# A change to a kernel

A Trainium2 kernel in Tile for eight cores. Each change is traced through the code before it is run; then its result is given, and at the end why.

## The inputs

From the reference program:

~~~python
D_MODEL = 2048
BATCH = 1
SEQ = 256
DEPTH = 2
GRID_W = 64
CTX_LEN = 256
N_MIXERS = 2
MIXER_MLA = 0
MIXER_FOURIER = 1
N_MLA_LAYERS = (DEPTH + 1) // 2
N_FNO_LAYERS = DEPTH // 2
N_HEADS = 16
Q_LORA = 512
KV_LORA = 512
QK_NOPE = 128
QK_ROPE = 64
V_DIM = 128
ROPE_BASE = 10000.0
Q_BLOCK = 128
SM_SCALE = (QK_NOPE + QK_ROPE) ** -0.5
FNO_GROUPS = 8
FNO_GROUP_DIM = D_MODEL // FNO_GROUPS
D_FF = 5632
CONV_W = 3
NORM_EPS = 1e-6
N_MOD = 6
kernel_name = "hybrid_mla_fnet_convffn_dit"
_drawn_inputs = setup_float32
def setup_float32(seed: int = 0) -> dict:
    key = jax.random.key(0)
    ks = jax.random.split(key, 20)
    nrm = jax.random.normal
    f32 = jnp.float32
    D = D_MODEL
    return {
        "x": nrm(ks[0], (BATCH, SEQ, D), f32),
        "c": nrm(ks[1], (BATCH, D), f32),
        "ctx": nrm(ks[2], (BATCH, CTX_LEN, D), f32),
        "c_ctx": nrm(ks[3], (D,), f32),
        "ada_w": nrm(ks[4], (DEPTH, D, N_MOD * D), f32) * D ** -0.5,
        "ada_b": nrm(ks[5], (DEPTH, N_MOD * D), f32) * 0.02,
        "norm1_g": 1.0 + 0.02 * nrm(ks[6], (DEPTH, D), f32),
        "norm2_g": 1.0 + 0.02 * nrm(ks[7], (DEPTH, D), f32),
        "mla_w_dqkv": nrm(ks[8], (N_MLA_LAYERS, D, Q_LORA + KV_LORA + QK_ROPE), f32) * D ** -0.5,
        "mla_q_norm_g": 1.0 + 0.02 * nrm(ks[9], (N_MLA_LAYERS, Q_LORA), f32),
        "mla_kv_norm_g": 1.0 + 0.02 * nrm(ks[10], (N_MLA_LAYERS, KV_LORA), f32),
        "mla_w_uq": nrm(ks[11], (N_MLA_LAYERS, Q_LORA, N_HEADS * (QK_NOPE + QK_ROPE)), f32) * Q_LORA ** -0.5,
        "mla_w_ukv": nrm(ks[12], (N_MLA_LAYERS, KV_LORA, N_HEADS * (QK_NOPE + V_DIM)), f32) * KV_LORA ** -0.5,
        "mla_w_o": nrm(ks[13], (N_MLA_LAYERS, N_HEADS * V_DIM, D), f32) * (N_HEADS * V_DIM) ** -0.5,
        "fno_w": nrm(ks[14], (N_FNO_LAYERS, D, D), f32) * D ** -0.5,
        "ffn_w_up": nrm(ks[15], (DEPTH, D, 2 * D_FF), f32) * D ** -0.5,
        "ffn_conv_w": nrm(ks[16], (DEPTH, CONV_W, 2 * D_FF), f32) * CONV_W ** -0.5,
        "ffn_conv_b": nrm(ks[17], (DEPTH, 2 * D_FF), f32) * 0.02,
        "ffn_w_down": nrm(ks[18], (DEPTH, D_FF, D), f32) * D_FF ** -0.5,
        "final_norm_g": 1.0 + 0.02 * nrm(ks[19], (D,), f32),
    }
def setup_float32(seed=0):
    import zlib
    import numpy as np
    out = dict(_drawn_inputs(seed))
    spreads = {}
    factors = {'norm1_g': 6.941,
     'norm2_g': 2.841,
     'mla_q_norm_g': 8.0,
     'mla_kv_norm_g': 8.0,
     'ffn_conv_b': 3.589,
     'final_norm_g': 2.922}
    for name, (base, spread) in spreads.items():
        noise = np.random.default_rng([zlib.crc32(name.encode()), seed]).standard_normal(out[name].shape)
        drawn = base * np.exp(spread * noise) if base else spread * noise
        out[name] = __import__('jax').numpy.asarray(drawn.astype(out[name].dtype))
    for name, factor in factors.items():
        out[name] = (out[name] * factor).astype(out[name].dtype)
    return out
def setup_inputs():
    return {k: jnp.asarray(v).astype(jnp.bfloat16) for k, v in setup_float32(0).items()}
~~~

## The kernel

This version passes the check below. Parts that the changes do not touch are left out, as marked.

~~~python
import numpy as np
import ml_dtypes
import concourse.bass as bass
import concourse.tile as tile
from concourse import mybir
BF = mybir.dt.bfloat16
F32 = mybir.dt.float32
F16 = mybir.dt.float16
ALU = mybir.AluOpType
ACTF = mybir.ActivationFunctionType
AX = mybir.AxisListType
DEP = mybir.DependencyInfo(mybir.DependencyClass.Sync, mybir.DependencyReason.DATA)
G8 = [list(range(8))]
A8 = ("core_a", "core_b", "hbm")
D = 2048
EPS = 1e-6
DFF = 5632
FF = DFF // 8
SM = 192 ** -0.5
CAP = 1100000
def input_shard_spec():
    return {
# ... lines 23 to 34 left out
def _tables():
    n = np.arange(256)
    rows, cols = n // 64, n % 64
# ... lines 38 to 49 left out
    rotT = rot.T
    ident = np.eye(128)
    early = np.concatenate([ident, rotT], 1)
    trig = np.concatenate([cos, sin], 1)
    th = 2 * np.pi * ((n[:, None] * n[None, :]) % 256) / 256.0
    C, S = np.cos(th) / 16.0, np.sin(th) / 16.0
# ... lines 56 to 60 left out
class _K:
    def __init__(self, tc, ins, outs):
        self.tc, self.nc, self.ins, self.outs = tc, tc.nc, ins, outs
        self.loads = []
        self.ncoll = 0
    def load(self, out, in_):
        i = self.nc.sync.dma_start(out=out, in_=in_)
        n = 2
        for d in out.shape:
            n *= d
        tot = n
        for prev, m in reversed(self.loads):
            tot += m
            if tot > CAP:
                self.tc.add_manual_dep(i.ins, prev.ins.name, DEP, reason="window")
                break
        self.loads.append((i, n))
        return i
    def coll(self, outs, sems):
        self.ncoll += 1
        return self.tc.collective(replica_groups=G8, shared_outs=outs, sems=sems)
    def run(self):
        tc, nc, ins = self.tc, self.nc, self.ins
        early_np, trig_np, late_np = _tables()
        early_d = nc.inline_tensor(early_np, name="early_tab")
# ... lines 86 to 88 left out
        with contextlib.ExitStack() as st:
            P = lambda name, bufs=1: st.enter_context(tc.sbuf_pool(name=name, bufs=bufs))
# ... lines 91 to 95 left out
            ET = mybir.EngineType
            with tc.manual_schedule(engines={ET.PE, ET.Activation, ET.DVE, ET.Pool, ET.SP}):
                self.body(early_d, trig_d, late_d)
    def mm(self, shape=(128, 512), dt=F32):
        return self.psp.tile(list(shape), dt, name="mm", tag="mm")
    def sm(self, shape, dt=F32):
        return self.psm.tile(list(shape), dt, name="smt", tag="smt", bufs=2)
    def rsq(self, out, in_, eps, lnk, name, shape):
        t = self.cp.tile(shape, F32, name=name)
        self.nc.scalar.activation(t[:], in_, ACTF.Ln, bias=eps)
        self.nc.scalar.activation(out[:], t[:], ACTF.Exp, scale=-0.5, bias=lnk)
    def body(self, early_d, trig_d, late_d):
        tc, nc, ins = self.tc, self.nc, self.ins
        cp, wp, tp = self.cp, self.wp, self.tp
        V, A, T, PL = nc.vector, nc.scalar, nc.tensor, nc.gpsimd
        T_ = lambda shape, dt, name, tag=None: cp.tile(list(shape), dt, name=name, tag=tag or name)
        pid = nc.sync.partition_id()
        xtok = T_([128, 2, 2, 256], BF, "xtok")
        for g, nm in ((1, "x"), (0, "ctx")):
            A.dma_start(out=xtok[:, g, :, :], in_=ins[nm].rearrange("o (s p) f -> p (o s) f", p=128))
        early = T_([128, 256], BF, "early")
        trig = T_([128, 512], F16, "trig")
        ident, rotT = early[:, 0:128], early[:, 128:256]
        cosT, sinT = trig[:, 0:256], trig[:, 256:512]
        PL.dma_start(out=early[:], in_=early_d[:, :])
        rc_ = T_([32, 128], BF, "rows_c")
        A.dma_start(out=rc_[0:16, :], in_=ins["c"].rearrange("o (k p) -> (o k) p", p=128))
        A.dma_start(out=rc_[16:32, :], in_=ins["c_ctx"].rearrange("(k p) -> k p", p=128))
        gpid = PL.partition_id()
        rows = T_([42, 128], BF, "rows")
        adab = ins["ada_b"].rearrange("l (m f) -> (l m) f", f=2048)
        for t in range(2):
            PL.dma_start(out=rows[18 + 12 * t : 30 + 12 * t, :],
                         in_=adab[:, t * 128 : t * 128 + 1920][:, bass.ds(gpid * 256, 128)])
        A.dma_start(out=rows[0:4, :], in_=ins["norm1_g"].rearrange("l (t p) -> (l t) p", p=128))
        A.dma_start(out=rows[4:8, :], in_=ins["norm2_g"].rearrange("l (t p) -> (l t) p", p=128))
        A.dma_start(out=rows[8:10, :], in_=ins["final_norm_g"].rearrange("(t p) -> t p", p=128))
        A.dma_start(out=rows[10:14, :], in_=ins["mla_q_norm_g"].rearrange("l (t p) -> (l t) p", p=128))
        A.dma_start(out=rows[14:18, :], in_=ins["mla_kv_norm_g"].rearrange("l (t p) -> (l t) p", p=128))
        pls = [wp.tile([128, 8, 192 + 64 * i], F16, name=f"pl{i}", tag=f"dnw{i}", bufs=1) for i in range(2)]
        rc1 = [wp.tile([128, 8, 192 + 64 * i], F16, name=f"rc1{i}", tag="dnw2" if i else "late", bufs=1) for i in range(2)]
        G = {}
        ada = {}
        def load_ada(l, m):
            w = wp.tile([128, 16, 256], BF, name="adaw", tag="adaw", bufs=3)
            src = ins["ada_w"][l, :, m * 2048 : (m + 1) * 2048][:, bass.ds(pid * 256, 256)]
            src = src.rearrange("(k p) n -> p k n", p=128)
            for q in range(4):
                self.load(w[:, q * 4 : q * 4 + 4, :], src[:, q * 4 : q * 4 + 4, :])
            ada[l, m] = w
        load_ada(0, 1)
        load_ada(0, 0)
        wdq = wp.tile([128, 2, 1152], BF, name="wdq")
# ... lines 149 to 152 left out
        wuq = wp.tile([128, 4, 384], BF, name="wuq")
# ... lines 154 to 157 left out
        wukv = wp.tile([128, 4, 512], BF, name="wukv")
# ... lines 159 to 161 left out
        trig_o = T_([128, 2, 32], F16, "trig_o")
        nc.sync.dma_start(out=trig[:], in_=trig_d[:, :])
        for i in range(2):
            nc.sync.dma_start(out=trig_o[:, i, :], in_=trig_d[:, i * 256 : (i + 1) * 256][:, bass.ds(pid * 32, 32)])
        def load_col(w, src):
            for q in range(4):
                self.load(w[:, q * 4 : q * 4 + 4, :], src[:, q * 4 : q * 4 + 4, :])
        load_ada(0, 2)
        load_ada(0, 4)
        wo = wp.tile([128, 16, 256], BF, name="wo", tag="wo", bufs=1)
        load_col(wo, ins["mla_w_o"].rearrange("o (t p) n -> p (o t) n", p=128))
        up, dn = {}, {}
        def load_upA(l):
            src = ins["ffn_w_up"][l]
            w = wp.tile([128, 16, 768], BF, name="upA", tag="upA", bufs=1)
            for q in range(8):
                for h in range(2):
                    s = src[q * 256 : (q + 1) * 256, h * DFF : (h + 1) * DFF][:, bass.ds(pid * FF, 384)]
                    self.load(w[:, q * 2 : q * 2 + 2, h * 384 : (h + 1) * 384], s.rearrange("(t p) n -> p t n", p=128))
            up[l, 0] = w
        def load_upB(l):
            src = ins["ffn_w_up"][l]
            w = wp.tile([128, 16, 640], BF, name="upB", tag="upB", bufs=1)
            for q in range(8):
                s = src[q * 256 : (q + 1) * 256, 0:DFF][:, bass.ds(pid * FF + 384, 320)]
                self.load(w[:, q * 2 : q * 2 + 2, 0:320], s.rearrange("(t p) n -> p t n", p=128))
                if q % 2:
                    sq = src[(q - 1) * 256 : (q + 1) * 256, DFF : 2 * DFF]
                    s = sq[:, bass.ds(pid * FF + 384, 256)]
                    self.load(w[:, q * 2 - 2 : q * 2 + 2, 384:640], s.rearrange("(t p) n -> p t n", p=128))
                    s = sq[:, bass.ds(pid * FF + 640, 64)]
                    self.load(w[:, q * 2 - 2 : q * 2 + 2, 320:384], s.rearrange("(t p) n -> p t n", p=128))
            up[l, 1] = w
        def load_dn(l):
            src = ins["ffn_w_down"][l]
            ws = []
            for jj in range(3):
                w = wp.tile([128, 2, 2048], BF, name="dnw", tag=f"dnw{jj}", bufs=1)
                for q in range(2):
                    j = jj * 2 + q
                    n = 128 if j < 5 else 64
                    for c in range(2):
                        cs_ = slice(c * 1024, (c + 1) * 1024)
                        self.load(w[0:n, q, cs_], src[j * 128 : j * 128 + n, cs_])
                ws.append(w)
            dn[l] = ws
        ones = T_([128, 128], BF, "ones")
        V.memset(ones[:], 1.0)
        epsD = T_([128, 4], F32, "epsD")
        V.memset(epsD[:, 3:4], float(np.log(512 ** 0.5)))
        V.memset(epsD[:, 1:2], 512 * EPS)
        mhalf = T_([128, 4], F32, "mhalf")
        V.memset(mhalf[:], -0.5)
        ones32 = T_([128, 128], F32, "ones32")
        PL.memset(ones32[:], 1.0)
        qrz = {}
        for h in range(2):
            qrz[h] = T_([128, 256], F16, f"qrz{h}")
            PL.memset(qrz[h][:], 0.0)
        V.memset(epsD[:, 0:1], EPS)
        dum = T_([128, 4], F32, "dum")
        sst = T_([128, 4], F32, "sst")
        xsq = T_([128, 4, 256], BF, "xsq", "pT0")
        ssp = T_([128, 8], BF, "ssp")
        ssx = T_([128, 8, 8], BF, "ssx")
        for i in (2, 3, 0, 1):
            A.activation(xsq[:, i, :], xtok[:, i // 2, i % 2, :], ACTF.Square, accum_out=sst[:, i : i + 1])
        cps = self.sm([128, 32], BF)
        T.transpose(cps[:], rc_[:, :], ident[0:32, 0:32])
        cs = T_([128, 16, 2], F16, "cs")
        A.activation(cs[:].rearrange("p k v -> p v k"), cps[:].rearrange("p (v k) -> p v k", v=2), ACTF.Silu)
        A.activation(dum[:, 0:1], epsD[:, 1:2], ACTF.Ln)
        A.activation(dum[:, 1:2], epsD[:, 1:2], ACTF.Exp)
        V.tensor_copy(ssp[:, 0:4], sst[:])
        V.tensor_tensor(ssp[:, 4:8], sst[:], ssp[:, 0:4], ALU.subtract)
        with self.coll([ssx[:]], 1) as cc:
            inc = cc.remote_dma_broadcast_einops(ssx[:], ssp[:], remote_sem=cc.sems[0], repeat="R p f -> S p R f")
            cc.wait_inc(cc.sems[0], inc, acquire=[ssx[:]])
        vec = T_([128, 42], F32, "vec")
        n1g = lambda l: vec[:, 2 * l : 2 + 2 * l]
        n2g = lambda l: vec[:, 4 + 2 * l : 6 + 2 * l]
        adabv = vec[:, 18:42].rearrange("p (t l m) -> p l m t", t=2, l=2)
        gg = T_([128, 4, 3], F32, "gg")
        v_kv = lambda ap: ap.rearrange("p (g r i) -> p r g i", g=2, r=8)
        v_x = lambda ap: ap.rearrange("p (r i) -> p r i", r=8)
        mods = {}
        def gemv(l, m, both=False, out=None):
            w = ada[l, m]
            n = 2 if both else 1
            ps = self.sm([128, 2, 2])
            for t in range(2):
                for k in range(16):
                    T.matmul(ps[:, t, 0:n], w[:, k, t * 128 : (t + 1) * 128], cs[:, k, 0:n],
                             start=k == 0, stop=k == 15)
            o = out if out is not None else T_([128, 2, 2], F32, f"mod{l}{m}")
            b = adabv[:, l, m, :]
            if both:
                V.tensor_tensor(o[:], ps[:], b.unsqueeze(2).broadcast_to([128, 2, 2]), ALU.add)
            else:
                V.tensor_tensor(o[:, :, 0], ps[:, :, 0], b, ALU.add)
            mods[l, m] = o
            return o
        def gvec(l, m, g, name, both=False, k=float(D) ** 0.5):
            o = mods[l, m]
            r = T_([128, 2, 2], F32, name)
            gs = T_([128, 2], F32, name + "s")
            V.tensor_scalar(gs[:], g, k, None, ALU.mult)
            for t in range(2):
                n = 2 if both else 1
                V.tensor_scalar(r[:, t, 0:n], o[:, t, 0:n], 1.0, gs[:, t : t + 1], ALU.add, ALU.mult)
            return r
        vps = self.sm([128, 42], BF)
        T.transpose(vps[:], rows[:, :], ident[0:42, 0:42])
        V.tensor_copy(vec[:], vps[:])
        for g in range(3):
            base = 10 if g == 0 else 14
            V.tensor_copy(gg[:, :, g], vec[:, base : base + 4])
        sc1 = gemv(0, 1, both=True)
        G1 = gvec(0, 1, n1g(0), "G1", both=True, k=1.0)
        xT = T_([128, 2, 256], BF, "xT")
        xps = self.mm([128, 2, 256], BF)
        for s in range(2):
            for t in range(2):
                T.transpose(xps[:, t, s * 128 : (s + 1) * 128], xtok[:, 1, s, t * 128 : (t + 1) * 128], ident)
        V.tensor_copy(xT[:], xps[:])
        sstot = T_([128, 4], F32, "sstot")
        V.tensor_reduce(sstot[:], ssx[:].rearrange("p r (v s) -> p s r v", v=2), AX.XY, ALU.add)
        r1l = T_([128, 4], F32, "r1l")
        r1t = T_([128, 4], F32, "r1t")
        A.activation(r1l[:], sstot[:], ACTF.Ln, scale=1.0 / D, bias=epsD[:, 0:1])
        A.activation(r1t[:], r1l[:], ACTF.Exp, scale=-0.5)
        xn = T_([128, 4, 256], F16, "xn", "pT1")
        for i in range(4):
            src = xtok[:, i // 2, i % 2, :]
            if i % 2:
                A.activation(xn[:, i, :], src, ACTF.Copy, scale=r1t[:, i : i + 1])
            else:
                V.tensor_scalar(xn[:, i, :], src, r1t[:, i : i + 1], None, ALU.mult)
        sh1 = gemv(0, 0, both=True)
        hs = T_([128, 2, 512], F16, "hs")
        for t in range(2):
            xp = self.mm()
            for i in range(4):
                T.matmul(xp[:, i * 128 : (i + 1) * 128], xn[:, i, t * 128 : (t + 1) * 128], ident, start=True, stop=True)
            V.tensor_scalar(hs[:, t, 256:512], xp[:, 256:512], G1[:, t, 0:1], sh1[:, t, 0:1], ALU.mult, ALU.add)
            A.activation(hs[:, t, 0:256], xp[:, 0:256], ACTF.Identity, scale=G1[:, t, 1:2], bias=sh1[:, t, 1:2])
        with self.coll([r[:] for r in rc1], 2) as cc:
            for i in range(2):
                pl = pls[i]
                ps = self.mm([128, 2, 256])
                for j2 in range(2):
                    j = 2 * i + j2
                    for t in range(2):
                        T.matmul(ps[:, j2, :], wdq[:, t, j * 128 : (j + 1) * 128], hs[:, t, 256:512],
                                 start=t == 0, stop=t == 1)
                for j2 in range(2):
                    (V.tensor_copy if j2 else A.copy)(pl[:, :, j2 * 96 : j2 * 96 + 32], v_x(ps[:, j2, :]))
                for j2 in range(2 + i):
                    ps = self.mm()
                    c0 = 512 + (2 * i + j2) * 128
                    for t in range(2):
                        T.matmul(ps[:], wdq[:, t, c0 : c0 + 128], hs[:, t, :], start=t == 0, stop=t == 1)
                    dst = pl[:, :, j2 * 96 + 32 : (j2 + 1) * 96] if j2 < 2 else pl[:, :, 192:256]
                    dst = dst.rearrange("p r (g i) -> p r g i", g=2)
                    V.tensor_copy(dst[:, :, 0, :], v_kv(ps[:])[:, :, 0, :])
                    A.copy(dst[:, :, 1, :], v_kv(ps[:])[:, :, 1, :])
                inc = cc.remote_dma_broadcast_einops(rc1[i][:], pl[:], remote_sem=cc.sems[i],
                                                     rearrange="R p S f -> S p R f")
                if i == 0:
                    inc0 = inc
            cc.wait_inc(cc.sems[0], inc0, acquire=[rc1[0][:]])
            cc.wait_inc(cc.sems[1], inc, acquire=[rc1[1][:]])
        load_ada(0, 3)
        load_upA(0)
# ... lines 336 to 340 left out
        late = wp.tile([128, 2048], BF, name="late", tag="late", bufs=1)
# ... lines 342 to 345 left out
        fno = wp.tile([128, 16, 256], BF, name="fno", tag="wo", bufs=1)
        load_col(fno, ins["fno_w"].rearrange("o (t p) n -> p (o t) n", p=128))
        load_upA(1)
        load_upB(1)
        load_ada(1, 3)
        load_ada(1, 5)
        load_dn(1)
        rc2 = T_([128, 8, 448], F16, "rc2", "B0")
        with self.coll([rc2[:]], 1) as cc:
            psA = self.mm([128, 384])
            csq = T_([128, 384], BF, "csq")
            cg = T_([128, 12, 32], F16, "cg", "x2")
            psC = self.mm([128, 96])
            for i in range(2):
                hc = slice(i * 192, (i + 1) * 192)
                for r in range(8):
                    T.matmul(psA[:, hc], ident, rc1[i][:, r, 0:192], start=r == 0, stop=r == 7)
            psB = self.mm([128, 2, 64])
            for r in range(8):
                T.matmul(psB[:, 0, :], ident, rc1[1][:, r, 192:256], start=r == 0, stop=r == 7)
            for i in range(2):
                hc = slice(i * 192, (i + 1) * 192)
                A.activation(csq[:, hc], psA[:, hc], ACTF.Square)
                V.tensor_tensor(cg[:, i * 6 : i * 6 + 6, :], psA[:, hc].rearrange("p (a i) -> p a i", i=32),
                                gg[:, i * 2 : i * 2 + 2, :].rearrange("p j g -> p (j g)").unsqueeze(2).broadcast_to([128, 6, 32]),
                                ALU.mult)
            krx = T_([128, 32], F16, "krx")
            V.tensor_copy(krx[:], psB[:, 0, 32:64])
            for j in range(4):
                T.matmul(psC[:], ones[:], csq[:, j * 96 : (j + 1) * 96], start=j == 0, stop=j == 3)
            T.matmul(psB[:, 1, 0:32], rotT, krx[:], start=True, stop=True)
            m2 = T_([128, 448], F16, "m2")
            r2 = T_([128, 96], F32, "r2")
            self.rsq(r2, psC[:], epsD[:, 1:2], epsD[:, 3:4], "r2a", [128, 96])
            V.tensor_copy(m2[:, 384:416], psB[:, 0, 0:32])
            t3 = T_([128, 2, 32], F32, "t3")
            V.tensor_tensor(t3[:, 0, :], psB[:, 0, 32:64], trig_o[:, 0, :], ALU.mult)
            V.tensor_tensor(t3[:, 1, :], psB[:, 1, 0:32], trig_o[:, 1, :], ALU.mult)
            V.tensor_tensor(m2[:, 416:448], t3[:, 0, :], t3[:, 1, :], ALU.add)
            V.tensor_tensor(m2[:, 0:384].rearrange("p (j f) -> p j f", j=4),
                            cg[:].rearrange("p (j g) i -> p j (g i)", g=3),
                            r2[:].unsqueeze(1).broadcast_to([128, 4, 96]), ALU.mult)
            inc = cc.remote_dma_broadcast_einops(rc2[:], m2[:], remote_sem=cc.sems[0], repeat="R p f -> S p R f")
            cc.wait_inc(cc.sems[0], inc, acquire=[rc2[:]])
        gemv(0, 2)
        gemv(0, 4)
        G2 = gvec(0, 4, n2g(0), "G2_0")
        cvr = T_([8, 1408], BF, "cvr")
# ... lines 394 to 408 left out
        def qproj(h):
            ps = self.mm([128, 256])
            for j in range(4):
                T.matmul(ps[:], wuq[:, j, h * 128 : (h + 1) * 128], cq(j), start=j == 0, stop=j == 3)
            qn[h] = T_([128, 256], F16, f"qn{h}")
            V.tensor_copy(qn[h][:], ps[:])
        def kproj(h):
            ps = self.mm()
            for j in range(4):
                T.matmul(ps[:], wukv[:, j, h * 256 : h * 256 + 128], ckv(j), start=j == 0, stop=j == 3)
            kn[h] = T_([128, 512], F16, f"kn{h}")
            A.copy(kn[h][:], ps[:])
# ... lines 421 to 424 left out
        t1 = tp.tile([128, 256], F32, name="t1", bufs=1)
        t2 = tp.tile([128, 256], F32, name="t2", bufs=1)
# ... lines 427 to 441 left out
        pTs = [T_([128, 4, 256], BF, f"pTt{h}", f"pT{h}") for h in range(2)]
        pss, nms, ps_, dgs = {}, {}, {}, {}
        def scores(b):
            h, qt = b
            ps = self.mm()
            qs = slice(qt * 128, (qt + 1) * 128)
            T.matmul(ps[:], qn[h][:, qs], kn[h][:], start=True, stop=False)
            T.matmul(ps[:], qrz[h][:, qs], rc2[:, :, 384:448], start=False, stop=True)
            pss[b] = ps
        def soft1(b):
            mx = tp.tile([128, 1], F32, name="mx", bufs=4)
            V.tensor_reduce(mx[:], pss[b][:], AX.X, ALU.max)
            nm = tp.tile([128, 1], F32, name="nm", bufs=4)
            V.tensor_scalar(nm[:], mx[:], -SM, None, ALU.mult)
            p = tp.tile([128, 512], BF, name="p", bufs=4)
            su = tp.tile([128, 1], F32, name="su", bufs=4)
            A.activation(p[:], pss[b][:], ACTF.Exp, bias=nm[:], scale=SM, accum_out=su[:])
            ps_[b], nms[b] = p, su
        def soft2(b):
            ri = tp.tile([128, 1], F32, name="ri", bufs=4)
            V.reciprocal(ri[:], nms[b][:])
            dg = tp.tile([128, 128], BF, name="dg", bufs=4)
            V.tensor_scalar(dg[:], ident, ri[:], None, ALU.mult)
            dgs[b] = dg
        def soft3(b):
            h, qt = b
            pt = self.mm([128, 4, 128])
            for kt in range(4):
                T.matmul(pt[:, kt, :], ps_[b][:, kt * 128 : (kt + 1) * 128], dgs[b][:], start=True, stop=True)
            qs = slice(qt * 128, (qt + 1) * 128)
            V.tensor_copy(pTs[h][:, 0:2, qs], pt[:, 0:2, :])
            A.copy(pTs[h][:, 2:4, qs], pt[:, 2:4, :])
        vps_ = {}
        def vproj(kp):
            ps = self.mm([128, 2, 256])
            for k2 in range(2):
                kt = kp * 2 + k2
                for j in range(4):
                    T.matmul(ps[:, k2, :], ckvc[:, j, 2 * kt : 2 * kt + 2, :], vr(j),
                             start=j == 0, stop=j == 3)
            vps_[kp] = ps
        def vcopy(kp):
            A.copy(vt[:, kp * 2 : kp * 2 + 2, :], vps_[kp][:])
        with self.coll([o[:] for o in oall], 2) as cc:
# ... lines 486 to 499 left out
            for h in range(2):
# ... lines 501 to 505 left out
                A.copy(om[h][:], ops[:])
                inc = cc.remote_dma_broadcast_einops(oall[h][:], om[h][:], remote_sem=cc.sems[h],
                                                     repeat="R p f -> S p R f")
            for h in range(2):
                cc.wait_inc(cc.sems[h], inc, acquire=[oall[h][:]])
        A.activation(dum[:, 2:3], epsD[:, 1:2], ACTF.Silu)
        gemv(0, 3)
        cvv = T_([128, 11, 8], F32, "cvv")
        cvp = self.sm([128, 11, 8], BF)
        for ct in range(11):
            o = 1280 if ct == 10 else (ct % 2) * 640 + (ct // 2) * 128
# ... lines 517 to 521 left out
        for l in range(2):
            csum[l] = T_([128, 11], F32, f"csum{l}")
            V.tensor_reduce(csum[l][:], cvv[:, :, l * 3 : l * 3 + 3], AX.X, ALU.add)
        def colproj(w, src):
            pp = [self.mm([128, 256]) for _ in range(2)]
            for h in range(2):
                for t in range(2):
                    for r in range(8):
                        T.matmul(pp[t][:], w[:, 2 * r + h, t * 128 : (t + 1) * 128], src[h][:, r, :],
                                 start=h == 0 and r == 0, stop=h == 1 and r == 7)
            return pp
        def ssq_tok(sq):
            ps = self.sm([128, 2])
            for s in range(2):
                for t in range(2):
                    T.matmul(ps[:, s : s + 1], sq[:, t, s * 128 : (s + 1) * 128], ones[:, 0:1],
                             start=t == 0, stop=t == 1)
            return ps
        def rstd_tok(view, name):
            tot = T_([128, 2], F32, name + "t")
            V.tensor_reduce(tot[:], view.rearrange("p r s -> p s r"), AX.X, ALU.add)
            r = T_([128, 2], F32, name)
            tote = T_([128, 2], F32, name + "e")
            V.tensor_scalar(tote[:], tot[:], D * EPS, None, ALU.add)
            PL.tensor_tensor(r[:], tote[:], mhalf[:, 0:2], ALU.pow)
            return r
        pays = {}
        def ffn_prep(l, shm):
            pays[l] = [T_([128, 258], BF, f"h2p{l}{t}") for t in range(2)]
            for t in range(2):
                V.memset(pays[l][t][:, 257:258], 0.0)
                V.tensor_copy(pays[l][t][:, 256:257], shm[:, t, 0:1])
        def ffn(l, pp, g1, res, x, Gm, gate, out, gap1, gap2):
# ... lines 555 to 558 left out
            sq = tp.tile([128, 2, 256], BF, name="sqx", tag="sqx")
            with self.coll([r[:] for r in rcv] + [ssr_[:]], 3) as cc:
# ... lines 561 to 569 left out
                for t in range(2):
                    cc.wait_inc(cc.sems[t], inc, acquire=[rcv[t][:]])
                cc.wait_inc(cc.sems[2], inc2, acquire=[ssr_[:]])
            for f in gap1:
                f()
            rt = rstd_tok(ssr_[:], f"rf{l}")
            dgf = T_([128, 2, 128], F32, f"dgf{l}", "dgf")
            for s in range(2):
                V.tensor_scalar(dgf[:, s, :], ident, rt[:, s : s + 1], None, ALU.mult)
            act = T_([128, 6, 256], BF, f"act{l}", "act")
            sv, ups = {}, {}
            def up_mm(ct, t):
                if t == 0:
                    ups[ct] = self.mm([128, 257])
                g, o = (0, (ct % 2) * 384 + (ct // 2) * 128) if ct < 6 else (1, (0, 384, 128, 512, 256)[ct - 6])
                for r in range(8):
                    T.matmul(ups[ct][:], up[l, g][:, 2 * r + t, o : o + 128], rcv[t][:, r, 0:257],
                             start=t == 0 and r == 0, stop=t == 1 and r == 7)
# ... lines 588 to 595 left out
            def conv1(ct):
                ps = ups[ct]
                v = tp.tile([128, 258], F32, name="vt_", bufs=3)
                V.tensor_tensor(v[:, 1:257], ps[:, 0:256], rb[:], ALU.mult)
                V.tensor_scalar(v[:, 0:258:257], ps[:, 256:257].broadcast_to([128, 2]), -1.0, None, ALU.mult)
                bb = tp.tile([128, 1], F32, name="bb", bufs=4)
                V.scalar_tensor_tensor(bb[:], ps[:, 256:257], csum[l][:, ct : ct + 1], cb_(l, ct), ALU.mult, ALU.add)
                a0 = tp.tile([128, 256], F32, name="a0", bufs=3)
                A.activation(a0[:], v[:, 1:257], ACTF.Identity, scale=cw_(l, 1, ct), bias=bb[:])
                st[ct] = (v, a0)
            def conv2(ct):
                v, a0 = st[ct]
                a1 = tp.tile([128, 256], F32, name="a1", bufs=2)
                V.scalar_tensor_tensor(a1[:], v[:, 0:256], cw_(l, 0, ct), a0[:], ALU.mult, ALU.add)
                a2 = tp.tile([128, 256], BF, name="a2", bufs=5)
                V.scalar_tensor_tensor(a2[:], v[:, 2:258], cw_(l, 2, ct), a1[:], ALU.mult, ALU.add)
                sv[ct] = a2
                if ct == 10:
                    sg = tp.tile([64, 256], BF, name="sgt", bufs=1)
                    A.activation(sg[:], a2[64:128, :], ACTF.Silu)
                    sv["g"] = sg
                elif ct % 2:
                    sg = tp.tile([128, 256], BF, name="sg", bufs=2)
                    A.activation(sg[:], a2[:], ACTF.Silu)
                    sv["g"] = sg
            def conv3(ct):
                if ct == 10:
                    V.tensor_tensor(act[0:64, 5, :], sv[10][0:64, :], sv["g"][:], ALU.mult)
                elif ct % 2:
                    V.tensor_tensor(act[:, ct // 2, :], sv[ct - 1][:], sv["g"][:], ALU.mult)
# ... lines 626 to 639 left out
            with self.coll([y[:] for y in yr], 2) as cc:
                dps = {}
                def down_mm(t, s2, js):
                    if js[0] == 0:
                        dps[t, s2] = self.mm([128, 2, 256])
                    ps = dps[t, s2]
                    for q in range(2):
                        f0 = (s2 * 2 + q) * 256 + t * 128
                        for j in js:
                            n = 128 if j < 5 else 64
                            T.matmul(ps[:, q, :], Wd[j // 2][0:n, j % 2, f0 : f0 + 128], act[0:n, j, :],
                                     start=j == 0 and q == 0, stop=j == 5 and q == 1)
                for s2 in range(4):
                    down_mm(0, s2, (0, 1, 2, 3))
# ... lines 654 to 664 left out
                for t in range(2):
                    cc.wait_inc(cc.sems[t], inc, acquire=[yr[t][:]])
            for t in range(2):
                ps = self.mm([128, 256])
# ... lines 669 to 673 left out
        def mod1(m, g=None):
            def f():
                gemv(1, m)
                if g is not None:
                    G[m] = gvec(1, m, g, f"G{m}b")
            return f
        ffn_prep(0, mods[0, 3])
        gemv5 = T_([128, 2, 2], F32, "mod05")
        pp = colproj(wo, oall)
        ffn(0, pp, mods[0, 2], lambda t: xT[:, t, :], x1, G2, gemv5, x2,
            [lambda: gemv(0, 5, out=gemv5), mod1(1, n1g(1))], [mod1(0), mod1(2)])
        G1b = G[1]
        sspay = T_([128, 2], BF, "sspay")
        ssr = T_([128, 8, 2], BF, "ssr")
        hf = T_([128, 2, 256], BF, "hf", "dgf")
        shf = T_([128, 2], BF, "shf")
        sqf = tp.tile([128, 2, 256], BF, name="sqx", tag="sqx")
        V.tensor_scalar(shf[:], mods[1, 0][:, :, 0], 16.0, None, ALU.mult)
        with self.coll([ssr[:]], 1) as cc:
# ... lines 693 to 697 left out
            inc = cc.remote_dma_broadcast_einops(ssr[:], sspay[:], remote_sem=cc.sems[0], repeat="R p f -> S p R f")
            cc.wait_inc(cc.sems[0], inc, acquire=[ssr[:]])
        csd = late[:, 0:1024].rearrange("p (t n) -> p t n", t=2)
        csn = late[:, 1024:2048].rearrange("p (t n) -> p t n", t=2)
# ... lines 702 to 717 left out
        with self.coll([f[:] for f in fall], 2) as cc:
# ... lines 719 to 730 left out
            for t in range(2):
                cc.wait_inc(cc.sems[t], inc, acquire=[fall[t][:]])
        mod1(3)()
        ffn_prep(1, mods[1, 3])
# ... lines 735 to 743 left out
        sqf = tp.tile([128, 2, 256], BF, name="sqx", tag="sqx")
# ... lines 745 to 750 left out
        fr = [wp.tile([128, 8, 256], BF, name=f"frcv{s}", tag=f"dnw{1 + s}", bufs=1) for s in range(2)]
        with self.coll([fsr[:]] + [f[:] for f in fr], 3) as cc:
# ... lines 753 to 755 left out
            for s in range(2):
# ... lines 757 to 760 left out
                inc = cc.remote_dma_broadcast_einops(fr[s][:], fp[s][:], remote_sem=cc.sems[s], repeat="R p f -> S p R f")
            cc.wait_inc(cc.sems[2], i0, acquire=[fsr[:]])
            for s in range(2):
                cc.wait_inc(cc.sems[s], inc, acquire=[fr[s][:]])
        rtl = rstd_tok(fsr[:], "rtl")
        od = self.outs[0].rearrange("o (s p) (r f) -> p (o s) r f", p=128, r=8)
        for s in range(2):
            for c in range(2):
# ... lines 769 to 774 left out
                (A if c else nc.sync).dma_start(out=od[:, s, cr, :], in_=ot[:])
def kernel(tc: tile.TileContext, ins: dict, outs: list) -> None:
    _K(tc, ins, outs).run()
~~~

## The check

Each version is built for the chip and then run in the instruction-level simulator with its race detector on. The run must end, and the outputs must be finite and agree with the reference within bounds. A version can fail by a data race, a semaphore race, a deadlock, NaN or inf, wrong values, a read of memory that it has not written, or a refusal by the build. The simulator fills memory that was never written with NaN and refuses most reads of bytes that still belong to an earlier tile. Tile gives a tile its slot at its first write; tiles of one tag take their slots in the order in which the code first writes them, while other ready work may be reordered; a deadlock over slots is found when the kernel is built.

## Change 1, to the kernel above

~~~diff
--- before.py
+++ after.py
@@ -100,10 +100,6 @@
         return self.psp.tile(list(shape), dt, name="mm", tag="mm")
     def sm(self, shape, dt=F32):
         return self.psm.tile(list(shape), dt, name="smt", tag="smt", bufs=2)
-    def rsq(self, out, in_, eps, lnk, name, shape):
-        t = self.cp.tile(shape, F32, name=name)
-        self.nc.scalar.activation(t[:], in_, ACTF.Ln, bias=eps)
-        self.nc.scalar.activation(out[:], t[:], ACTF.Exp, scale=-0.5, bias=lnk)
     def body(self, early_d, trig_d, late_d):
         tc, nc, ins = self.tc, self.nc, self.ins
         cp, wp, tp = self.cp, self.wp, self.tp
@@ -117,21 +113,20 @@
         trig = T_([128, 512], F16, "trig")
         ident, rotT = early[:, 0:128], early[:, 128:256]
         cosT, sinT = trig[:, 0:256], trig[:, 256:512]
-        PL.dma_start(out=early[:], in_=early_d[:, :])
         rc_ = T_([32, 128], BF, "rows_c")
-        A.dma_start(out=rc_[0:16, :], in_=ins["c"].rearrange("o (k p) -> (o k) p", p=128))
-        A.dma_start(out=rc_[16:32, :], in_=ins["c_ctx"].rearrange("(k p) -> k p", p=128))
+        PL.dma_start(out=rc_[0:16, :], in_=ins["c"].rearrange("o (k p) -> (o k) p", p=128))
+        PL.dma_start(out=rc_[16:32, :], in_=ins["c_ctx"].rearrange("(k p) -> k p", p=128))
+        A.dma_start(out=early[:], in_=early_d[:, :])
+        rows = T_([42, 128], BF, "rows")
+        PL.dma_start(out=rows[0:4, :], in_=ins["norm1_g"].rearrange("l (t p) -> (l t) p", p=128))
         gpid = PL.partition_id()
-        rows = T_([42, 128], BF, "rows")
         adab = ins["ada_b"].rearrange("l (m f) -> (l m) f", f=2048)
         for t in range(2):
             PL.dma_start(out=rows[18 + 12 * t : 30 + 12 * t, :],
                          in_=adab[:, t * 128 : t * 128 + 1920][:, bass.ds(gpid * 256, 128)])
-        A.dma_start(out=rows[0:4, :], in_=ins["norm1_g"].rearrange("l (t p) -> (l t) p", p=128))
-        A.dma_start(out=rows[4:8, :], in_=ins["norm2_g"].rearrange("l (t p) -> (l t) p", p=128))
-        A.dma_start(out=rows[8:10, :], in_=ins["final_norm_g"].rearrange("(t p) -> t p", p=128))
-        A.dma_start(out=rows[10:14, :], in_=ins["mla_q_norm_g"].rearrange("l (t p) -> (l t) p", p=128))
-        A.dma_start(out=rows[14:18, :], in_=ins["mla_kv_norm_g"].rearrange("l (t p) -> (l t) p", p=128))
+        dum = T_([128, 4], F32, "dum")
+        V.memset(dum[:], 0.0)
+        A.activation(dum[:, 0:1], dum[:, 1:2], ACTF.Silu)
         pls = [wp.tile([128, 8, 192 + 64 * i], F16, name=f"pl{i}", tag=f"dnw{i}", bufs=1) for i in range(2)]
         rc1 = [wp.tile([128, 8, 192 + 64 * i], F16, name=f"rc1{i}", tag="dnw2" if i else "late", bufs=1) for i in range(2)]
         G = {}
@@ -171,6 +166,7 @@
         wo = wp.tile([128, 16, 256], BF, name="wo", tag="wo", bufs=1)
         load_col(wo, ins["mla_w_o"].rearrange("o (t p) n -> p (o t) n", p=128))
         up, dn = {}, {}
+        dnt = wp.tile([128, 2048], BF, name="dnt")
         def load_upA(l):
             src = ins["ffn_w_up"][l]
             w = wp.tile([128, 16, 768], BF, name="upA", tag="upA", bufs=1)
@@ -196,20 +192,18 @@
             src = ins["ffn_w_down"][l]
             ws = []
             for jj in range(3):
-                w = wp.tile([128, 2, 2048], BF, name="dnw", tag=f"dnw{jj}", bufs=1)
-                for q in range(2):
+                w = wp.tile([128, 2 if jj < 2 else 1, 2048], BF, name="dnw", tag=f"dnw{jj}", bufs=1)
+                for q in range(2 if jj < 2 else 1):
                     j = jj * 2 + q
-                    n = 128 if j < 5 else 64
                     for c in range(2):
                         cs_ = slice(c * 1024, (c + 1) * 1024)
-                        self.load(w[0:n, q, cs_], src[j * 128 : j * 128 + n, cs_])
-                ws.append(w)
+                        self.load(w[:, q, cs_], src[j * 128 : (j + 1) * 128, cs_])
+                    ws.append(w[:, q, :])
+            self.load(dnt[0:64, :], src[640:704, :])
+            ws.append(dnt[:])
             dn[l] = ws
         ones = T_([128, 128], BF, "ones")
         V.memset(ones[:], 1.0)
-        epsD = T_([128, 4], F32, "epsD")
-        V.memset(epsD[:, 3:4], float(np.log(512 ** 0.5)))
-        V.memset(epsD[:, 1:2], 512 * EPS)
         mhalf = T_([128, 4], F32, "mhalf")
         V.memset(mhalf[:], -0.5)
         ones32 = T_([128, 128], F32, "ones32")
@@ -218,20 +212,24 @@
         for h in range(2):
             qrz[h] = T_([128, 256], F16, f"qrz{h}")
             PL.memset(qrz[h][:], 0.0)
-        V.memset(epsD[:, 0:1], EPS)
-        dum = T_([128, 4], F32, "dum")
+        act = T_([128, 6, 256], BF, "act")
+        PL.memset(act[64:128, 5, :], 0.0)
+        PL.memset(dnt[64:128, :], 0.0)
         sst = T_([128, 4], F32, "sst")
         xsq = T_([128, 4, 256], BF, "xsq", "pT0")
         ssp = T_([128, 8], BF, "ssp")
         ssx = T_([128, 8, 8], BF, "ssx")
         for i in (2, 3, 0, 1):
             A.activation(xsq[:, i, :], xtok[:, i // 2, i % 2, :], ACTF.Square, accum_out=sst[:, i : i + 1])
+        A.dma_start(out=rows[4:8, :], in_=ins["norm2_g"].rearrange("l (t p) -> (l t) p", p=128))
+        A.dma_start(out=rows[8:10, :], in_=ins["final_norm_g"].rearrange("(t p) -> t p", p=128))
+        A.dma_start(out=rows[10:14, :], in_=ins["mla_q_norm_g"].rearrange("l (t p) -> (l t) p", p=128))
+        A.dma_start(out=rows[14:18, :], in_=ins["mla_kv_norm_g"].rearrange("l (t p) -> (l t) p", p=128))
         cps = self.sm([128, 32], BF)
         T.transpose(cps[:], rc_[:, :], ident[0:32, 0:32])
         cs = T_([128, 16, 2], F16, "cs")
         A.activation(cs[:].rearrange("p k v -> p v k"), cps[:].rearrange("p (v k) -> p v k", v=2), ACTF.Silu)
-        A.activation(dum[:, 0:1], epsD[:, 1:2], ACTF.Ln)
-        A.activation(dum[:, 1:2], epsD[:, 1:2], ACTF.Exp)
+        A.activation(dum[:, 1:2], dum[:, 2:3], ACTF.Exp)
         V.tensor_copy(ssp[:, 0:4], sst[:])
         V.tensor_tensor(ssp[:, 4:8], sst[:], ssp[:, 0:4], ALU.subtract)
         with self.coll([ssx[:]], 1) as cc:
@@ -245,7 +243,8 @@
         v_kv = lambda ap: ap.rearrange("p (g r i) -> p r g i", g=2, r=8)
         v_x = lambda ap: ap.rearrange("p (r i) -> p r i", r=8)
         mods = {}
-        def gemv(l, m, both=False, out=None):
+        gps = {}
+        def gemv_mm(l, m, both=False):
             w = ada[l, m]
             n = 2 if both else 1
             ps = self.sm([128, 2, 2])
@@ -253,6 +252,9 @@
                 for k in range(16):
                     T.matmul(ps[:, t, 0:n], w[:, k, t * 128 : (t + 1) * 128], cs[:, k, 0:n],
                              start=k == 0, stop=k == 15)
+            gps[l, m] = ps
+        def gemv_add(l, m, both=False, out=None):
+            ps = gps[l, m]
             o = out if out is not None else T_([128, 2, 2], F32, f"mod{l}{m}")
             b = adabv[:, l, m, :]
             if both:
@@ -261,6 +263,9 @@
                 V.tensor_tensor(o[:, :, 0], ps[:, :, 0], b, ALU.add)
             mods[l, m] = o
             return o
+        def gemv(l, m, both=False, out=None):
+            gemv_mm(l, m, both)
+            return gemv_add(l, m, both, out)
         def gvec(l, m, g, name, both=False, k=float(D) ** 0.5):
             o = mods[l, m]
             r = T_([128, 2, 2], F32, name)
@@ -270,26 +275,21 @@
                 n = 2 if both else 1
                 V.tensor_scalar(r[:, t, 0:n], o[:, t, 0:n], 1.0, gs[:, t : t + 1], ALU.add, ALU.mult)
             return r
+        gemv_mm(0, 1, both=True)
         vps = self.sm([128, 42], BF)
         T.transpose(vps[:], rows[:, :], ident[0:42, 0:42])
         V.tensor_copy(vec[:], vps[:])
+        gemv_add(0, 1, both=True)
+        G1 = gvec(0, 1, n1g(0), "G1", both=True, k=1.0)
         for g in range(3):
             base = 10 if g == 0 else 14
             V.tensor_copy(gg[:, :, g], vec[:, base : base + 4])
-        sc1 = gemv(0, 1, both=True)
-        G1 = gvec(0, 1, n1g(0), "G1", both=True, k=1.0)
-        xT = T_([128, 2, 256], BF, "xT")
-        xps = self.mm([128, 2, 256], BF)
-        for s in range(2):
-            for t in range(2):
-                T.transpose(xps[:, t, s * 128 : (s + 1) * 128], xtok[:, 1, s, t * 128 : (t + 1) * 128], ident)
-        V.tensor_copy(xT[:], xps[:])
         sstot = T_([128, 4], F32, "sstot")
         V.tensor_reduce(sstot[:], ssx[:].rearrange("p r (v s) -> p s r v", v=2), AX.XY, ALU.add)
         r1l = T_([128, 4], F32, "r1l")
         r1t = T_([128, 4], F32, "r1t")
-        A.activation(r1l[:], sstot[:], ACTF.Ln, scale=1.0 / D, bias=epsD[:, 0:1])
-        A.activation(r1t[:], r1l[:], ACTF.Exp, scale=-0.5)
+        V.tensor_scalar(r1l[:], sstot[:], 1.0 / D, EPS, ALU.mult, ALU.add)
+        PL.tensor_tensor(r1t[:], r1l[:], mhalf[:], ALU.pow)
         xn = T_([128, 4, 256], F16, "xn", "pT1")
         for i in range(4):
             src = xtok[:, i // 2, i % 2, :]
@@ -299,36 +299,52 @@
                 V.tensor_scalar(xn[:, i, :], src, r1t[:, i : i + 1], None, ALU.mult)
         sh1 = gemv(0, 0, both=True)
         hs = T_([128, 2, 512], F16, "hs")
+        xps_ = []
         for t in range(2):
-            xp = self.mm()
-            for i in range(4):
-                T.matmul(xp[:, i * 128 : (i + 1) * 128], xn[:, i, t * 128 : (t + 1) * 128], ident, start=True, stop=True)
-            V.tensor_scalar(hs[:, t, 256:512], xp[:, 256:512], G1[:, t, 0:1], sh1[:, t, 0:1], ALU.mult, ALU.add)
-            A.activation(hs[:, t, 0:256], xp[:, 0:256], ACTF.Identity, scale=G1[:, t, 1:2], bias=sh1[:, t, 1:2])
+            for g in range(2):
+                xp = self.mm([128, 256])
+                for i in range(2):
+                    T.matmul(xp[:, i * 128 : (i + 1) * 128], xn[:, 2 * g + i, t * 128 : (t + 1) * 128], ident,
+                             start=True, stop=True)
+                xps_.append(xp)
+        sh1 = gemv(0, 0, both=True)
+        for t in range(2):
+            V.tensor_scalar(hs[:, t, 256:512], xps_[2 * t + 1][:], G1[:, t, 0:1], sh1[:, t, 0:1], ALU.mult, ALU.add)
+            A.activation(hs[:, t, 0:256], xps_[2 * t][:], ACTF.Identity, scale=G1[:, t, 1:2], bias=sh1[:, t, 1:2])
         with self.coll([r[:] for r in rc1], 2) as cc:
-            for i in range(2):
+            def dq(i, k):
+                ev = A.copy if i else V.tensor_copy
                 pl = pls[i]
-                ps = self.mm([128, 2, 256])
-                for j2 in range(2):
-                    j = 2 * i + j2
-                    for t in range(2):
-                        T.matmul(ps[:, j2, :], wdq[:, t, j * 128 : (j + 1) * 128], hs[:, t, 256:512],
-                                 start=t == 0, stop=t == 1)
-                for j2 in range(2):
-                    (V.tensor_copy if j2 else A.copy)(pl[:, :, j2 * 96 : j2 * 96 + 32], v_x(ps[:, j2, :]))
-                for j2 in range(2 + i):
+                if k == 0:
+                    ps = self.mm([128, 2, 256])
+                    for j2 in range(2):
+                        j = 2 * i + j2
+                        for t in range(2):
+                            T.matmul(ps[:, j2, :], wdq[:, t, j * 128 : (j + 1) * 128], hs[:, t, 256:512],
+                                     start=t == 0, stop=t == 1)
+                    ev(pl[:, :, 0:192].rearrange("p r (j f) -> p r j f", j=2)[:, :, :, 0:32],
+                       ps[:].rearrange("p j (r i) -> p r j i", r=8))
+                else:
                     ps = self.mm()
-                    c0 = 512 + (2 * i + j2) * 128
+                    c0 = 512 + (2 * i + k - 1) * 128
                     for t in range(2):
                         T.matmul(ps[:], wdq[:, t, c0 : c0 + 128], hs[:, t, :], start=t == 0, stop=t == 1)
-                    dst = pl[:, :, j2 * 96 + 32 : (j2 + 1) * 96] if j2 < 2 else pl[:, :, 192:256]
-                    dst = dst.rearrange("p r (g i) -> p r g i", g=2)
-                    V.tensor_copy(dst[:, :, 0, :], v_kv(ps[:])[:, :, 0, :])
-                    A.copy(dst[:, :, 1, :], v_kv(ps[:])[:, :, 1, :])
-                inc = cc.remote_dma_broadcast_einops(rc1[i][:], pl[:], remote_sem=cc.sems[i],
-                                                     rearrange="R p S f -> S p R f")
-                if i == 0:
-                    inc0 = inc
+                    dst = pl[:, :, (k - 1) * 96 + 32 : k * 96] if k < 3 else pl[:, :, 192:256]
+                    ev(dst.rearrange("p r (g i) -> p r g i", g=2), v_kv(ps[:]))
+            incs = []
+            for k in range(4):
+                for i in ((1, 0) if k < 3 else (1,)):
+                    dq(i, k)
+            for i in range(2):
+                incs.append(cc.remote_dma_broadcast_einops(rc1[i][:], pls[i][:], remote_sem=cc.sems[i],
+                                                           rearrange="R p S f -> S p R f"))
+            inc0, inc = incs
+            xT = T_([128, 2, 256], BF, "xT")
+            xps = self.mm([128, 2, 256], BF)
+            for s in range(2):
+                for t in range(2):
+                    T.transpose(xps[:, t, s * 128 : (s + 1) * 128], xtok[:, 1, s, t * 128 : (t + 1) * 128], ident)
+            V.tensor_copy(xT[:], xps[:])
             cc.wait_inc(cc.sems[0], inc0, acquire=[rc1[0][:]])
             cc.wait_inc(cc.sems[1], inc, acquire=[rc1[1][:]])
         load_ada(0, 3)
@@ -352,39 +368,42 @@
         load_dn(1)
         rc2 = T_([128, 8, 448], F16, "rc2", "B0")
         with self.coll([rc2[:]], 1) as cc:
-            psA = self.mm([128, 384])
             csq = T_([128, 384], BF, "csq")
             cg = T_([128, 12, 32], F16, "cg", "x2")
-            psC = self.mm([128, 96])
+            m2 = T_([128, 448], F16, "m2")
+            psA = [self.mm([128, 192 + 64 * i]) for i in range(2)]
             for i in range(2):
-                hc = slice(i * 192, (i + 1) * 192)
+                n = 192 + 64 * i
                 for r in range(8):
-                    T.matmul(psA[:, hc], ident, rc1[i][:, r, 0:192], start=r == 0, stop=r == 7)
-            psB = self.mm([128, 2, 64])
-            for r in range(8):
-                T.matmul(psB[:, 0, :], ident, rc1[1][:, r, 192:256], start=r == 0, stop=r == 7)
+                    T.matmul(psA[i][:], ident, rc1[i][:, r, :], start=r == 0, stop=r == 7)
+                A.activation(csq[:, i * 192 : (i + 1) * 192], psA[i][:, 0:192], ACTF.Square)
+            psC = self.sm([96, 1])
+            for j in range(4):
+                T.matmul(psC[:], csq[:, j * 96 : (j + 1) * 96], ones[:, 0:1], start=j == 0, stop=j == 3)
+            krx = T_([128, 32], F16, "krx")
+            V.tensor_copy(krx[:], psA[1][:, 224:256])
+            r2l = T_([96, 1], F32, "r2l")
+            r2 = T_([96, 1], F32, "r2")
+            V.tensor_scalar(r2l[:], psC[:], 1.0 / 512, EPS, ALU.mult, ALU.add)
+            PL.tensor_tensor(r2[:], r2l[:], mhalf[0:96, 0:1], ALU.pow)
+            psK = self.sm([128, 32])
+            T.matmul(psK[:], rotT, krx[:], start=True, stop=True)
             for i in range(2):
-                hc = slice(i * 192, (i + 1) * 192)
-                A.activation(csq[:, hc], psA[:, hc], ACTF.Square)
-                V.tensor_tensor(cg[:, i * 6 : i * 6 + 6, :], psA[:, hc].rearrange("p (a i) -> p a i", i=32),
+                V.tensor_tensor(cg[:, i * 6 : i * 6 + 6, :], psA[i][:, 0:192].rearrange("p (a i) -> p a i", i=32),
                                 gg[:, i * 2 : i * 2 + 2, :].rearrange("p j g -> p (j g)").unsqueeze(2).broadcast_to([128, 6, 32]),
                                 ALU.mult)
-            krx = T_([128, 32], F16, "krx")
-            V.tensor_copy(krx[:], psB[:, 0, 32:64])
-            for j in range(4):
-                T.matmul(psC[:], ones[:], csq[:, j * 96 : (j + 1) * 96], start=j == 0, stop=j == 3)
-            T.matmul(psB[:, 1, 0:32], rotT, krx[:], start=True, stop=True)
-            m2 = T_([128, 448], F16, "m2")
-            r2 = T_([128, 96], F32, "r2")
-            self.rsq(r2, psC[:], epsD[:, 1:2], epsD[:, 3:4], "r2a", [128, 96])
-            V.tensor_copy(m2[:, 384:416], psB[:, 0, 0:32])
+            dg2 = T_([96, 96], F32, "dg2")
+            V.tensor_scalar(dg2[:], ident[0:96, 0:96], r2[:], None, ALU.mult)
+            psR = self.mm([128, 96])
+            T.matmul(psR[:], ones32[0:96, :], dg2[:], start=True, stop=True)
+            V.tensor_copy(m2[:, 384:416], psA[1][:, 192:224])
             t3 = T_([128, 2, 32], F32, "t3")
-            V.tensor_tensor(t3[:, 0, :], psB[:, 0, 32:64], trig_o[:, 0, :], ALU.mult)
-            V.tensor_tensor(t3[:, 1, :], psB[:, 1, 0:32], trig_o[:, 1, :], ALU.mult)
+            V.tensor_tensor(t3[:, 0, :], krx[:], trig_o[:, 0, :], ALU.mult)
+            V.tensor_tensor(t3[:, 1, :], psK[:], trig_o[:, 1, :], ALU.mult)
             V.tensor_tensor(m2[:, 416:448], t3[:, 0, :], t3[:, 1, :], ALU.add)
             V.tensor_tensor(m2[:, 0:384].rearrange("p (j f) -> p j f", j=4),
                             cg[:].rearrange("p (j g) i -> p j (g i)", g=3),
-                            r2[:].unsqueeze(1).broadcast_to([128, 4, 96]), ALU.mult)
+                            psR[:].unsqueeze(1).broadcast_to([128, 4, 96]), ALU.mult)
             inc = cc.remote_dma_broadcast_einops(rc2[:], m2[:], remote_sem=cc.sems[0], repeat="R p f -> S p R f")
             cc.wait_inc(cc.sems[0], inc, acquire=[rc2[:]])
         gemv(0, 2)
@@ -469,8 +488,7 @@
             for kt in range(4):
                 T.matmul(pt[:, kt, :], ps_[b][:, kt * 128 : (kt + 1) * 128], dgs[b][:], start=True, stop=True)
             qs = slice(qt * 128, (qt + 1) * 128)
-            V.tensor_copy(pTs[h][:, 0:2, qs], pt[:, 0:2, :])
-            A.copy(pTs[h][:, 2:4, qs], pt[:, 2:4, :])
+            (A.copy if qt else V.tensor_copy)(pTs[h][:, :, qs], pt[:])
         vps_ = {}
         def vproj(kp):
             ps = self.mm([128, 2, 256])
@@ -508,7 +526,7 @@
                                                      repeat="R p f -> S p R f")
             for h in range(2):
                 cc.wait_inc(cc.sems[h], inc, acquire=[oall[h][:]])
-        A.activation(dum[:, 2:3], epsD[:, 1:2], ACTF.Silu)
+        A.activation(dum[:, 3:4], dum[:, 2:3], ACTF.Silu)
         gemv(0, 3)
         cvv = T_([128, 11, 8], F32, "cvv")
         cvp = self.sm([128, 11, 8], BF)
@@ -576,7 +594,6 @@
             dgf = T_([128, 2, 128], F32, f"dgf{l}", "dgf")
             for s in range(2):
                 V.tensor_scalar(dgf[:, s, :], ident, rt[:, s : s + 1], None, ALU.mult)
-            act = T_([128, 6, 256], BF, f"act{l}", "act")
             sv, ups = {}, {}
             def up_mm(ct, t):
                 if t == 0:
@@ -646,8 +663,7 @@
                     for q in range(2):
                         f0 = (s2 * 2 + q) * 256 + t * 128
                         for j in js:
-                            n = 128 if j < 5 else 64
-                            T.matmul(ps[:, q, :], Wd[j // 2][0:n, j % 2, f0 : f0 + 128], act[0:n, j, :],
+                            T.matmul(ps[:, q, :], Wd[j][:, f0 : f0 + 128], act[:, j, :],
                                      start=j == 0 and q == 0, stop=j == 5 and q == 1)
                 for s2 in range(4):
                     down_mm(0, s2, (0, 1, 2, 3))
~~~

### Trace

1. The hunks in order:
 - `rsq` goes.
 - The start-up DMAs change queue: `rc_`, `rows[0:4]` on Pool, `early` on ACT. `dum` is memset and used for a Silu.
 - New tile `dnt` [128, 2048] BF in `wp`.
 - `load_dn`: the `dnw2` tile shrinks to one row block, and rows 640:704 go to `dnt[0:64]`.
 - `epsD` goes. `act` is hoisted, and Pool zeroes `act[64:128, 5]` and `dnt[64:128]`.
 - Four `rows` DMAs move behind the Squares.
 - `gemv` is split in two; `gg` moves; `r1t` becomes a Pool `pow`.
 - `gemv(0, 0)` now stands twice; `xp` is split into four `mm` tiles.
 - The `pl` packing is rewritten as `dq(i, k)`; `xT` moves into that collective.
 - The rc2 section uses `psA[0..1]`, `psC` [96,1], `psK`, `dg2`, `psR`.
 - `soft3` uses one copy per block; the Silu dummy writes `dum[:, 3:4]`; `ffn` loses its own `act`; `down_mm` reads `Wd[j]` and `act[:, j, :]` on all 128 partitions.

2. `rows`: is each of the 42 partitions written before `T.transpose(vps[:], rows[:, :], ...)`? 0:4 and 18:42 come from Pool, 4:8, 8:10, 10:14, 14:18 from ACT, all issued above the transpose. `rc_` 0:32 is covered by two Pool DMAs. `dum` is memset whole, and its three activations read columns 1, 2 and 2, all written. These close.

3. The `smt` tag has two slots. The order is `cps`, `gps[0,1]`, `vps`, then `gemv(0,0)` twice. `vps` needs `cps` released, which the Silu into `cs` does. The first `gemv(0,0)` needs `vps` or `gps[0,1]` released, by the copy into `vec` or by `gemv_add` just behind it on DVE. No cycle. The doubled `gemv(0, 0)` makes two tiles of tag `mod00`; the first has no reader, since `sh1` is rebound before use, so its slot frees after its write. `ada[0,0]` is read twice, both before `load_ada(0, 3)` takes over its slot. Redundant, with the same value.

4. `r1t`: `sstot/D + EPS` raised to -0.5 matches the former `Ln`/`Exp` pair. Pool reads SBUF only (`r1l`, `mhalf`), as the engine requires. For rc2, the old factor was exp(-0.5 ln(sum + 512 EPS) + ln sqrt 512), equal to (sum/512 + EPS)^-0.5, the new `r2l` and `r2`. `psC` is `csq` block (K=128, M=96) against `ones[:, 0:1]`, giving [96,1]. `psR` is `ones32[0:96, :]` (K=96, M=128) against diagonal `dg2`, giving row value r2[f] on every partition. `psR` is the single PSUM input of the final multiply. Agreed.

5. `dq`: for i=0, k=1,2 give c0 = 512, 640; for i=1, k=1,2,3 give 768, 896, 1024, the old numbers. Destinations are 32:96, 128:192 and 192:256; k=0 fills 0:32 and 96:128 through the `j=2` view with f=96. All 192 or 256 columns are covered. Source and destination are both [128, 8, 2, 32]. `rc1[1]` columns 224:256 still feed `krx`, and 192:224 feed `m2[:, 384:416]`.

6. `act`: one tile now serves both layers. `conv3` writes rows 0:64 of block 5 and whole blocks 0..4; rows 64:128 of block 5 stay zero. `dnt[64:128]` is zero too, so the added products are 0 times 0. Layer 1's writes of `act` come after layer 0's reads in program order, a WAR that Tile orders.

7. `dnt`: which load does layer 0 read? `load_dn(1)` is printed ahead of `rc2`, while `ffn(0, ...)` is called far below. The call `load_dn(0)` is not printed. `dnw0`, `dnw1`, `dnw2` get a fresh tile per call, so `dn[0]` and `dn[1]` hold distinct tiles, and the later tile waits for the earlier one's slot. `dnt` is made once, outside `load_dn`. Hence `self.load(dnt[0:64, :], src[640:704, :])` of layer 1 is a second write of the same tile, traced before layer 0's reads of `Wd[5]`. Dependencies follow program order, so layer 0's j=5 matmul depends on layer 1's load. By itself that would give the wrong weights for 64 of 704 rows.

8. Can that load be issued in time? `load` uses `nc.sync.dma_start`, and `manual_schedule` includes SP, so the SP order is the code's: in `load_dn(1)`, first `dnw0`, `dnw1`, `dnw2`, then `dnt`. The Trainium skill's DMA page says that semaphore waits happen on the issuing sequencer before dispatch. So `dnt`'s load stays behind the first `dnw0` load of layer 1, which waits until every layer 0 reader of `dnw0` (bufs=1) has finished.

9. Those readers are in `down_mm` on PE, also in code order. The first calls are `down_mm(0, s2, (0, 1, 2, 3))` for s2 = 0..3, for t=0 only. The calls for j=4, 5 and for t=1 are left out. In any call with both 4 and 5 in `js`, the printed loop runs q=0: j=4, j=5, then q=1: j=4, j=5. The j=5 matmul at q=0 waits for `dnt`'s layer 1 load. Behind it on PE is the q=1 j=4 matmul, a reader of layer 0's `dnw2`. Layer 1's `dnw2` load needs that reader finished, and `dnt`'s load is behind it on SP.

10. Does the cycle hinge on the hidden order of calls? For it to vanish, every layer 0 reader of `dnw0`, `dnw1` and `dnw2`, both t, would have to precede the first j=5 matmul. `dps` would then hold eight [128, 2, 256] F32 tiles, each a full 2 KiB bank, all unfinished, since `stop` comes at j=5. PSUM has 8 banks, and `smt` takes two of them, so at most six are left for `mm`. Such an order has no room. Thus: PE j=5 waits for `dnt` layer 1; that waits on SP behind a `dnw` load; that waits for later PE matmuls.

11. `soft3`, the remaining place: one copy per block covers the 4 × 128 columns that the two half copies covered, with qt choosing the engine. It closes.

12. Weighed: the shared `dnt` carries two faults, stale-layer weights and a queue cycle. The cycle stands in the way of any output, and both SP and PE follow the written order, so it is met first and on every schedule. The arithmetic rewrites check out. The forecast is a deadlock between layer 1's down-projection loads and layer 0's j=5 matmuls, most likely found at the build.

Verdict before the run: it deadlocks (chance of passing: 4 in 100).

### Result

The version deadlocked.

~~~text
concourse.bass_interp.DeadlockException: Deadlock detected!
Tile adaw_525 (needed by I-526, InstDMACopy from kernel.py::67) is waiting for a slot of tag 'adaw' (without tag= or offset=, a tile's tag is its name) of pool 'weights' (bufs=3); all of that tag's slots are held by adaw_468, adaw_476, adaw_481.
If the tiles on a line above must be live at the same time, raise bufs= for their tag or give some of them another tag.
Core 0, ins I-527, InstDMACopy from kernel.py::67 deadlocked waiting for instruction I-526, InstDMACopy from kernel.py::67 to start in instruction I-527
Core 0, ins I-528, InstDMACopy from kernel.py::67 deadlocked waiting for instruction I-527, InstDMACopy from kernel.py::67 to start in instruction I-528
Core 0, ins I-533, InstDMACopy from kernel.py::67 deadlocked waiting for instruction I-532, InstDMACopy from kernels/tile_own_5a58470acd6
~~~

## Trying a fix

Steps 7 to 9 found it: layer 0's j=5 matmul waits for layer 1's `dnt` load. On SP that load sits behind `I-526`, which needs an `adaw` slot, likely freed by a gemv of `gap2` queued on PE behind that matmul.

~~~diff
--- before.py
+++ after.py
@@ -167,5 +167,4 @@
         load_col(wo, ins["mla_w_o"].rearrange("o (t p) n -> p (o t) n", p=128))
         up, dn = {}, {}
-        dnt = wp.tile([128, 2048], BF, name="dnt")
         def load_upA(l):
             src = ins["ffn_w_up"][l]
@@ -200,5 +199,7 @@
                         self.load(w[:, q, cs_], src[j * 128 : (j + 1) * 128, cs_])
                     ws.append(w[:, q, :])
+            dnt = wp.tile([128, 2048], BF, name="dnt", tag="dnt", bufs=1)
             self.load(dnt[0:64, :], src[640:704, :])
+            self.load(dnt[64:128, :], src[576:640, :])
             ws.append(dnt[:])
             dn[l] = ws
@@ -215,5 +216,4 @@
         act = T_([128, 6, 256], BF, "act")
         PL.memset(act[64:128, 5, :], 0.0)
-        PL.memset(dnt[64:128, :], 0.0)
         sst = T_([128, 4], F32, "sst")
         xsq = T_([128, 4, 256], BF, "xsq", "pT0")
~~~

Each layer gets its own `dnt` tile, so layer 0's matmul depends only on layer 0's load. One slot keeps the SBUF total, and no Pool memset waits for it. Rows 64:128 hold finite weights that meet the zeros of `act[64:128, 5, :]`, so they add nothing. The extra load shifts the `CAP` window only towards earlier loads. The remaining risk is a left-out user of tag `act` or a second fault hidden so far. Chance of passing: 82 in 100.

The patched version passed the check.

The run confirms the check passes once each `load_dn` call makes its own `dnt`; the patched version was not run on a chip. It cures the fault. It gives up the zeroed weight rows: `dnt[64:128]` takes a second load of rows 576:640 per layer, cancelled only by the zeros in `act[64:128, 5, :]`. That a gemv of `gap2` frees the `adaw` slot was guessed from left-out lines. The try has the `CAP` window the wrong way round: with the extra load counted, the loads after it can come to wait for more recent loads, never for older ones, though still only for loads written before them.

## Why change 1 failed

Tile orders conflicting accesses to one tile by the order in which the code writes them, whichever layer a write is meant for. A slot wait arises between different tiles of one tag, not between accesses to one tile. That `dnt` is shared is read from the code; the message gives only the slot wait. Before the change, rows 640:704 went into a `dnw2` tile made in each call, so an early `load_dn(1)` waited for a slot and left layer 0's tile alone.

On a chip. The build stops while the instructions are being ordered, so no program exists and nothing reaches a chip.

The trace in hindsight. The forecast of a deadlock was right. Step 7 decided it by finding that `dnt` is shared and that layer 1's write is traced before layer 0's reads. Steps 8 to 10 close a cycle through the `dnw` slots, but SP stopped before reaching them, at an `adaw` load; that link was missed. Step 9 rested on left-out `down_mm` calls, and step 10 bounded them by banks. The deadlock came before any output, so the stale rows of step 7 were never seen. In the patched version each layer reads its own tile, which removes them too.

To carry over. When a weight moves from a tile made per call to one made once, check that every prefetch of the next layer's copy is written after the last read of the current one, and follow what the issuing queue must pass before that load.
